# A change to a kernel

A Trainium2 kernel in raw Bass. Each change is traced through the code before it is run; then its result is given, and at the end why.

## The inputs

From the reference program:

~~~python
D_MODEL = 1024
BATCH = 1
SEQ = 256
DEPTH = 2
A_HEADS = 4
A_HEAD_DIM = 128
D_A = A_HEADS * A_HEAD_DIM
CHUNK = 128
B_GROUPS = 4
D_B = D_MODEL - D_A
B_CONV = 3
D_IN_AB = 2 * D_A + 3 * D_B
D_RNN = D_MODEL
LRU_HEADS = 8
LRU_HEAD_DIM = D_RNN // LRU_HEADS
C_CONV = 4
LRU_C = 8.0
N_GROUPS = 4
EXPERTS_PER_GROUP = 8
N_EXPERTS = N_GROUPS * EXPERTS_PER_GROUP
TOP_K = 2
D_EXPERT = 512
MOE_BLOCK = 128
N_EVEN = (DEPTH + 1) // 2
N_ODD = DEPTH // 2
EPS = 1e-6
POOL_WINDOWS = (2, 4, 8, 16)
POOL_GROUPS = len(POOL_WINDOWS)
POOL_GROUP_DIM = D_MODEL // 8
POOL_DIM = POOL_GROUPS * POOL_GROUP_DIM
POOL_WMAX = max(POOL_WINDOWS)
HEAD_DIM = 64
N_Q_HEADS = D_MODEL // 128
N_KV_HEADS = 2
GQA_GROUP = N_Q_HEADS // N_KV_HEADS
ATTN_DIM = N_Q_HEADS * HEAD_DIM
KV_DIM = N_KV_HEADS * HEAD_DIM
WINDOW = 128
BLOCK = 128
ROPE_THETA = 500000.0
ROT_DIM = HEAD_DIM // 4
N_BRANCHES = 2
IN_DIM = POOL_DIM + ATTN_DIM + 2 * KV_DIM + N_BRANCHES * D_MODEL
D_FF = 2816
def setup_inputs(seed=0):
    out = dict(first_inputs(seed))
    for name, value in second_inputs(seed + 1).items():
        if name != "x":
            out[name + "_2"] = value
    return out
def setup_inputs(seed=0):
    import zlib
    import numpy as np
    out = dict(_drawn_inputs(seed))
    spreads = {}
    factors = {'c_b_a': 8.0,
     'c_b_x': 5.849,
     'moe_b_rg': 4.089,
     'q_norm_2': 8.0,
     'k_norm_2': 8.0,
     'sinks_2': 46.118}
    for name, (base, spread) in spreads.items():
        noise = np.random.default_rng([zlib.crc32(name.encode()), seed]).standard_normal(out[name].shape)
        drawn = base * np.exp(spread * noise) if base else spread * noise
        out[name] = __import__('jax').numpy.asarray(drawn.astype(out[name].dtype))
    for name, factor in factors.items():
        out[name] = (out[name] * factor).astype(out[name].dtype)
    return out
~~~

## The kernel

This version passes the check below. Parts that the changes do not touch are left out, as marked.

~~~python
import numpy as np
import concourse.bass as bass
from concourse import mybir
from concourse.alu_op_type import AluOpType as ALU
F32 = mybir.dt.float32
I32 = mybir.dt.int32
BF16 = mybir.dt.bfloat16
F32R = mybir.dt.float32r
ACTF = mybir.ActivationFunctionType
X = mybir.AxisListType.X
P = 128
D = 1024
KD = D // P
T = 256
TT = T // P
# ... lines 16 to 18 left out
N_GROUPS, PER_GROUP = 4, 8
N_EXP = N_GROUPS * PER_GROUP
D_EXP = 512
FE = D_EXP // P
CAP = 32
QUAD = P // CAP
QUADS = N_EXP // QUAD
D_FF = 2816
GF = 2
# ... lines 28 to 36 left out
RING = 6
CHUNK = 256
RING_F = KD * CHUNK
EXP_F = KD * D_EXP
WORK_F = 8320
SCRATCH_F = 10080
def constant_table():
    i = np.arange(P)
    parts = [("ident", np.eye(P)), ("ones", np.ones((P, P))), ("mean", np.full((P, P), 1.0 / D))]
# ... lines 46 to 48 left out
    parts.append(("iota", np.tile(np.arange(CAP, dtype=np.float64), (P, 1))))
    parts.append(("rank_g", np.tile(N_GROUPS - np.arange(N_GROUPS), (P, 1))))
    parts.append(("rank_e", np.tile(N_EXP - np.arange(N_EXP), (P, 1))))
# ... lines 52 to 57 left out
    parts.append(("rcount", np.tile(cnt.reshape(1, -1), (P, 1))))
# ... lines 59 to 61 left out
    where, at = {}, 0
    for name, v in parts:
        where[name] = (at, v.shape[1])
        at += v.shape[1]
    return where, np.concatenate([v for _, v in parts], axis=1).astype(np.float32)
def small_layout():
    cols = [("norm_mix_g", 2 * KD), ("norm_ffn_g", 2 * KD), ("norm_final_g", KD),
# ... lines 69 to 73 left out
    where, at = {}, 0
    for name, n in cols:
        where[name] = (at, n)
        at += n
    return where, at
def dense_chunks():
    def cols(n, l, c0, w=CHUNK):
        return lambda f: of_rows(f(n, l)[:, c0:c0 + w])
# ... lines 82 to 85 left out
    def heads_of(n, l):
        return lambda f: f(n, l).swapaxes(0, 1).reshape(P, -1)
# ... lines 88 to 96 stand in the diff
    ffn_order = [("g", 0), ("u", 0), ("g", 1), ("u", 1)]
    for n in range(N_GRP):
        ffn_order += [("d", n)] + ([("g", n + 2), ("u", n + 2)] if n + 2 < N_GRP else [])
    for l in range(2):
        for s, w in ((f"f1{l}", "w_ffn1"), (f"m{l}", None), (f"f2{l}", "w_ffn2")):
# ... lines 102 to 108 stand in the diff
            chunks += [((s, "wp", c), cols("w_pool_branch_2", l, c * 512, 512), False) for c in range(2)]
            chunks += [((s, "wa", c), attn_rows("w_attn_branch_2", l, c * 512), False) for c in range(2)]
            chunks += [((s, 13 + c), cols("w_out_2", l, c * CHUNK), True) for c in range(4)]
    return chunks
class Signal:
    def __init__(self, nc, name, known, step=1):
        self.sem, self.step, self.n = nc.alloc_semaphore(name), step, 0
        self.name, self.known, self.at = name, known.get(name), {}
    def up(self, *event):
        self.n += self.step
        self.at[event] = self.n
        return self.sem
    def value(self, event):
        return self.step if self.known is None else self.known[event]
class Waiting:
    def __init__(self, e):
        self.e, self.seen = e, {}
    def wait_ge(self, signal, *event):
        value = signal.value(event)
        if self.seen.get(signal.name, 0) < value:
            self.seen[signal.name] = value
            self.e.wait_ge(signal.sem, value)
def build(nc, a, out, known):
    G, V, S, TE = nc.gpsimd, nc.vector, nc.scalar, nc.tensor
    PE, ACT, DVE, POOL, SP = (Waiting(e) for e in (nc.tensor, nc.scalar, nc.vector, nc.gpsimd, nc.sync))
    mm = nc.tensor.matmul
    signals = []
    def signal(name, step=1):
        s = Signal(nc, name, known, step)
        signals.append(s)
        return s
    products = signal("products")
    rounded = signal("rounded")
    acted = signal("acted")
    remainder = signal("remainder")
    vec = signal("vec")
    pooled = signal("pooled")
    consts_loaded, small_loaded, rows_loaded = (signal(n, 16) for n in ("consts_loaded", "small_loaded", "rows_loaded"))
    x_loaded = [signal(f"x{i}_loaded", 16) for i in range(2)]
    routers_loaded, ws_loaded, stored = (signal(n, 16) for n in ("routers_loaded", "ws_loaded", "stored"))
    dense_loaded = [signal(f"dense{s}_loaded", 16) for s in range(RING)]
    matrix_loaded = [signal(f"matrix{s}_loaded", 16) for s in range(RING)]
    tail_loaded = [[signal(f"tail{x}{f}_loaded", 16) for f in range(4)] for x in range(2)]
    extra_loaded = [signal(f"extra{s}_loaded", 16) for s in range(3)]
    cw, _ = constant_table()
    sw, n_small = small_layout()
    n_const = sum(n for _, n in cw.values())
    base = (nc.sbuf_base + 63) // 64 * 64
# ... lines 157 to 162 left out
    def k_view(ap, n):
        return ap.rearrange("p (k n) -> p k n", n=n)
    consts, _ = place("consts", n_const)
    small, _ = place("small", n_small)
    xflat, _ = place("xT", KD * T)
    hflat, _ = place("hT", KD * T)
    xT, hT = k_view(xflat, T), k_view(hflat, T)
    work, work_at = place("work", WORK_F)
    rinv, _ = place("rinv", T + 8)
    root_inverse, rinv, of_token = rinv, rinv[:, 0:T], rinv[:, T:T + TT]
    both = [place(n, KD)[0] for n in ("gain_both", "gain_squared")]
    most_tokens, _ = place("most_tokens", 2, I32)
    zeros, _ = place("zeros", 256, F32)
    zeros = nc.alloc_sbuf_tensor_at("zeros16", [P, 512], BF16, offset=_)[:, :]
    probe, _ = place("probe", 1)
    n_route = KD * (N_GROUPS + N_EXP)
    routers, _ = place("routers", 2 * n_route)
# ... lines 180 to 193 left out
    scratch, _ = place("scratch", SCRATCH_F, F32, ring3_at + 16 * GF * T)
    ps = nc.alloc_psum_tensor("ps", [P, 8, 512], F32)
    bank = [ps[:, b, :] for b in range(8)]
    again_done = {(l, tag): (nc.alloc_semaphore(f"pe_{tag}{l}"), nc.alloc_semaphore(f"act_{tag}{l}"),
# ... lines 198 to 207 left out
    def view(m, at, n, w=T):
        return m[:, at:at + n * w].rearrange("p (k t) -> p k t", k=n)
# ... lines 210 to 267 left out
    chunks = dense_chunks()
    order = [key for key, _, _ in chunks]
    place_of = {key: n % RING for n, key in enumerate(order)}
# ... lines 271 to 277 stand in the diff
        if key[1] == "d":
            return ap[:, f * D:(f + 1) * D]
        return k_view(ap, CHUNK)[:, :, f * P:(f + 1) * P]
    def half_of(key, f, j):
        ap = w_halves[turn[key] % 2][j][:, f * D:(f + 1) * D]
        return ap if key[1] == "d" else k_view(ap, P)
# ... lines 284 to 289 left out
    before = dict(zip(STAGES, ["in"] + STAGES))
    GAIN = {"ab": small_of("norm_mix_g", 0, KD), "moe0": small_of("norm_ffn_g", 0, KD),
# ... lines 292 to 305 left out
    def x_event(s, q):
        p = before[s]
        if p == "in":
            return (x_loaded[q // 2],)
        return (vec, "mx", int(p[3]), QUADS - 1, q) if p.startswith("moe") else (vec, "x", p, q)
    def over_tiles(row):
        return row.unsqueeze(1).to_broadcast([P, 2, T])
    def seq(ins, *event):
        ins.then_inc(vec.up(*event), 1)
        DVE.e.wait_ge(vec.sem, vec.n)
        DVE.seen[vec.name] = vec.n
    def pool_seq(ins, *event):
        ins.then_inc(pooled.up(*event), 1)
# ... lines 319 to 324 stand in the diff
    N_MATRIX = 2 * QUADS * RING
# ... lines 326 to 332 stand in the diff
                break
            if taken[n] not in spare or len(taken) <= N_MATRIX - 9:
                taken.append(taken[n])
        last, after = {}, []
        for n, where in enumerate(taken):
            after.append(last.get(where))
            last[where] = n
        return taken, after, last
    PLACES = [places(l) for l in range(2)]
    def matrix_event(l, pr, s):
        ring, i = PLACES[l][0][pr * RING + s]
        at = {"a": 0, "b": 3, "x": 6}[ring] + i
        return (expert_ring + extra)[at], (matrix_loaded + extra_loaded)[at]
    FURTHER = [expert_ring[0:3] + expert_ring[4:6] + [extra[EXTRA[l][1][0] // 2]] for l in range(2)]
    def read_by(l, n):
        pr, s = divmod(n, RING)
        return ("gu", l, pr, s // 2) if s < 4 else ("down", l, pr)
    def last_of(l, *where):
        return read_by(l, PLACES[l][2][where])
    PT_BANK = (0, 1, 4, 5, 6, 7)
    BRANCH_BANK = ((2, 3, 0, 1), (4, 5, 6, 7))
    def pe_program(_):
        emptied = [()] * 8
        def claim(b, *by):
# ... lines 357 to 362 stand in the diff
            return mm(o, w[1], x[0], start=False, stop=stop, **kw)
        def square_mean(s, b):
            claim(b, acted, "rms", s)
            PE.wait_ge(vec if s in ("ab", "lru") else pooled, "ss", s)
            mm(bank[b][:, 0:T], C("mean"), square_sum[:, 0:T], start=True, stop=False)
            ins = mm(bank[b][:, 0:T], C("mean"), square_sum[:, T:2 * T], start=False, stop=True)
# ... lines 369 to 377 left out
        def tile_products(key, b, ready, x=h_halves, ks=range(KD)):
            w = weights(key)
            for f in range(2):
                PE.wait_ge(remainder, key, f)
                for n, k in enumerate(ks):
                    PE.wait_ge(*ready(k))
                    ins = triple(bank[b][:, f * T:(f + 1) * T], [v[:, f, k, :] for v in w],
                                 [v[:, k, :] for v in x], n == 0, n == KD - 1)
                ins.then_inc(products.up(key, f), 1)
        def token_products(key, b, s):
            w = weights(key)
            PE.wait_ge(remainder, key, 1)
            for tt in range(TT):
                for k in range(KD):
                    PE.wait_ge(remainder, "h", s, k)
                    ins = triple(bank[b][:, tt * CHUNK:(tt + 1) * CHUNK],
                                 [h[:, k, tt * P:(tt + 1) * P] for h in h_halves],
                                 [v[:, :, k, :] for v in w], k == 0, k == KD - 1)
            ins.then_inc(products.up(key, 1), 1)
        def h_of(s):
            return lambda k: (remainder, "h", s, k)
# ... lines 399 to 426 left out
        def sums_of_tokens(s, q):
# ... lines 428 to 433 left out
            x = k_view(square_sum, T) if q == 2 else pair(squares_of_moe, 3)
            for tt in range(TT):
                for j in range(2):
                    ins = mm(bank[5 * tt][:, 0:1], x[:, j, tt * P:(tt + 1) * P], C("mean")[:, 0:1],
                             start=q == 2 and j == 0, stop=q == 3 and j == 1)
# ... lines 439 to 447 stand in the diff
            for j, b in enumerate((3, 4, 5, 6, 7, 1, 3, 4)):
                claim(b, vec, *out_of[j])
                tile_products(("ab", 2 + j), b, h_of("ab"))
                if j == 1:
                    PE.wait_ge(vec, "ws", NA - 1)
                    claim(2, acted, "wsT")
# ... lines 454 to 466 left out
        def lru():
            wa, wx = (k_view(slot(("lru", n))[:, 0:KD * P], P) for n in ("c_w_a", "c_w_x"))
            def gates(g):
                for m in range(2):
                    claim(2 + m, acted, "tanh", g, m)
                    for f in range(2):
                        h = 2 * g + f
                        PE.wait_ge(vec, "xr", h)
                        ins = mm(bank[2 + m][:, f * T:(f + 1) * T], (wa, wx)[m][:, h, :], lru_xr[:, h, :], start=True, stop=True)
# ... lines 476 to 482 stand in the diff
                PE.wait_ge(dense_loaded[place_of["lru", n]], "lru", n)
            for j in range(4):
                if j < 2:
                    gates(j)
                elif j == 2:
# ... lines 488 to 490 left out
                tile_products(("lru", 4 + j), 4 + j, h_of("lru"))
            project("lru", 8, lambda k: (remainder, "gy", k // 2))
        def as_loaded(key, b, ready, x):
            w = k_view(slot(key), CHUNK)
            PE.wait_ge(dense_loaded[place_of[key]], *key)
            for f in range(2):
                for k in range(KD):
# ... lines 498 to 503 stand in the diff
                claim(1 + b, acted, "h_tok", l, b)
# ... lines 505 to 516 left out
            mm(b7[:, 2 * N_EXP:3 * N_EXP], C("ones"), chosen[:, 1, :], start=False, stop=True).then_inc(
# ... lines 518 to 531 left out
        def gate_up(pr, m, matrix, ks=range(KD)):
            half = D_EXP // 2
            for k in ks:
                for x in range(2):
                    w = k_view(matrix[x], D_EXP)
                    for hf in range(2):
                        c = (2 * x + hf) * CAP
                        ins = mm(bank[2 + pr][c:c + CAP, m * half:(m + 1) * half],
                                 xs[:, k, (2 * pr + x) * CAP:(2 * pr + x + 1) * CAP],
                                 w[:, k, hf * half:(hf + 1) * half], start=k == 0, stop=k == KD - 1)
            return ins
        def down_pair(pr, matrix, fs=range(FE)):
# ... lines 544 to 561 left out
        def quad(l, qd):
# ... lines 563 to 567 left out
            claim(5, acted, "spread", l, qd)
            PE.wait_ge(vec, "pick_g", l, qd)
            transposes(5, pick_g).then_inc(products.up("pickT", l, qd), 1)
            PE.wait_ge(acted, "xs", l, qd)
            PE.wait_ge(vec, "xs", l, qd)
# ... lines 573 to 578 stand in the diff
                        PE.wait_ge(event, l, 2 * qd + pr, 2 * m + x)
                        matrix.append(where)
                    if 2 * qd + pr + m == 0:
                        gate_up(pr, m, matrix, range(KD // 2)).then_inc(products.up("gu", l, 0, 0, "half"), 1)
                        gate_up(pr, m, matrix, range(KD // 2, KD)).then_inc(products.up("gu", l, 0, 0), 1)
                        continue
                    gate_up(pr, m, matrix).then_inc(products.up("gu", l, 2 * qd + pr, m), 1)
# ... lines 586 to 595 left out
                matrix = []
                for x in range(2):
                    where, event = matrix_event(l, 2 * qd + pr, 4 + x)
                    PE.wait_ge(event, l, 2 * qd + pr, 4 + x)
                    matrix.append(where)
                down_pair(pr, matrix).then_inc(products.up("down", l, 2 * qd + pr), 1)
            PE.wait_ge(acted, "y", l, qd)
            PE.wait_ge(vec, "y", l, qd)
            PE.wait_ge(acted, "spread", l, qd)
# ... lines 605 to 610 stand in the diff
                for x in range(2):
                    PE.wait_ge(tail_loaded[x][f], l)
                ins = down_pair(pr, [where for where, _ in matrix], [f])
            ins.then_inc(products.up("down", l, LAST_PAIR), 1)
        def again(l, most):
            with TE.If(most > CAP):
                TE.wait_ge(vec.sem, vec.value(("mx", l, QUADS - 1, 3)))
# ... lines 618 to 620 left out
        def further(l, tag, passes):
            fp, fa, fv, fm, _ = again_done[l, tag]
            with TE.Fori(0, passes) as p:
                with TE.Fori(0, QUADS) as g:
# ... lines 625 to 631 left out
                    for pr in range(2):
# ... lines 633 to 635 left out
                        gate_up(pr, 1, FURTHER[l][2:4]).then_inc(fp, 1)
# ... lines 637 to 642 left out
                    for q, b in enumerate((5, 0, 1, 4)):
                        ins = combine(b, q)
                    ins.then_inc(fp, 1)
                    TE.wait_ge(fv, it * 14 + 14)
# ... lines 647 to 653 stand in the diff
                    square_mean(s, 3)
            def down(g):
# ... lines 656 to 672 left out
            PE.wait_ge(vec, "zeros")
# ... lines 674 to 779 left out
        if key in (("ab", 0), ("ab", 1)) or (key[0][0] == "m" and key[1] in (0, 1, 2)):
# ... lines 781 to 784 left out
    def act_program(_):
# ... lines 786 to 791 left out
        def hi(key, halves=(0, 1)):
            ACT.wait_ge(dense_loaded[place_of[key]], *key)
            for f in halves:
                if turn[key] >= 2:
                    ACT.wait_ge(products, *used(halved[turn[key] - 2], f))
                if key[0] in ("lru", "f10"):
                    ACT.wait_ge(products, *last_of(0 if key[0] == "lru" else 1, "b", turn[key] % 2))
                S.copy(half_of(key, f, 0), tile_of(slot(key), key, f)).then_inc(rounded.up(key, f), 1)
        def square_for_tokens(s, q):
            if q == 0:
                table(ACTF.Sqrt)
            ACT.wait_ge(*x_event(s, q))
            S.activation(pair(squares_of_moe, q), pair(xT, q), ACTF.Square).then_inc(acted.up("sq", s, q), 1)
        def gained(s, q):
            ACT.wait_ge(*x_event(s, q))
            if s == "lru":
                ACT.wait_ge(products, *last_of(0, "b", 2))
            elif s == "f10":
                ACT.wait_ge(products, *last_of(1, "b", 2))
                ACT.wait_ge(vec, "gain_both")
            elif halves_free[s]:
                ACT.wait_ge(products, *halves_free[s])
# ... lines 814 to 819 stand in the diff
            elif s != "ab":
                ACT.wait_ge(products, "ms", before[s])
            for q in range(4):
                S.activation(pair(hT, q), pair(xT, q), ACTF.Square).then_inc(acted.up("sq", s, q), 1)
        def rms_later(s, b):
            ACT.wait_ge(products, "ms", s)
# ... lines 826 to 836 stand in the diff
            hi(("ab", 2))
            rms_later("ab", 0)
            hi(("ab", 3))
            ACT.wait_ge(vec, "rinv", "ab")
            for j in range(2):
                ACT.wait_ge(products, ("ab", j), 1)
                for tt in range(TT):
                    c = slice(j * CHUNK, (j + 1) * CHUNK)
                    ins = S.activation(v_tok_ab[:, tt, c], bank[1 + j][:, tt * CHUNK:(tt + 1) * CHUNK], ACTF.Gelu_apprx_tanh,
                                       scale=of_token[:, tt:tt + 1], accum_out=ab_stat[:, 2 * tt + j:2 * tt + j + 1])
                ins.then_inc(acted.up("v", j), 1)
            for j in range(2):
                hi(("ab", 4 + j))
                ACT.wait_ge(vec, "us", j)
                S.activation(pair(ab_y, j), pair(ab_y, j), ACTF.Gelu_apprx_tanh).then_inc(acted.up("u", j), 1)
# ... lines 852 to 861 left out
            S.activation(ab_stat[:, 8:10], ab_stat[:, 8:10], ACTF.Sqrt).then_inc(acted.up("std"), 1)
# ... lines 863 to 870 left out
        def project(s, first, ahead):
            after = after_of(s)
            for j in range(4):
                if j:
                    (gained if after in LATER else square_for_tokens)(after, j - 1)
                if j < len(ahead):
                    hi(ahead[j])
            (gained if after in LATER else square_for_tokens)(after, 3)
# ... lines 879 to 887 stand in the diff
            rms_later("lru", 3)
            hi(("lru", 3))
            def first_tap(j):
                ACT.wait_ge(vec, "xr_in", j)
                for c in (2 * j, 2 * j + 1):
                    ins = S.activation(lru_xr[:, c, :], lru_pad[:, c, 0:T], ACTF.Identity, bias=small_of("c_conv_b", c, 1),
                                       scale=small_of("c_conv_w", c, 1))
                ins.then_inc(acted.up("tap", j), 1)
            def gates(g):
# ... lines 897 to 916 left out
                S.activation(pair(lru_xr, g), pair(lru_ra, g), ACTF.Square).then_inc(acted.up("ra_squared", g), 1)
# ... lines 918 to 940 left out
        def moe(l):
# ... lines 942 to 947 left out
            for b in range(4):
                ACT.wait_ge(products, "h_tok", s, b)
                S.activation(h_tok[:, 4 * b * P:4 * (b + 1) * P], bank[1 + b], ACTF.Copy,
                             scale=of_token[:, b // 2:b // 2 + 1]).then_inc(acted.up("h_tok", l, b), 1)
# ... lines 952 to 954 left out
            S.activation(g, g, ACTF.Exp).then_inc(acted.up("exp_g", l), 1)
            ACT.wait_ge(vec, "second", l)
            S.activation(gmx[:, :, 4:5], gmx[:, :, 4:5], ACTF.Exp).then_inc(acted.up("exp_e", l), 1)
            if l == 0:
                ACT.wait_ge(vec, "lam")
                S.activation(lru_cst[:, 1, :], lru_cst[:, 2, :], ACTF.Exp).then_inc(acted.up("lam"), 1)
# ... lines 961 to 968 left out
        def quad(l, qd):
            ACT.wait_ge(products, "gather", l, qd, 0)
            if qd:
                ACT.wait_ge(products, "gu", l, 2 * qd - 1, 1)
# ... lines 973 to 977 left out
            for pr in range(2):
                ACT.wait_ge(products, "gu", l, 2 * qd + pr, 1)
# ... lines 980 to 987 stand in the diff
            with S.If(most > CAP):
                S.wait_ge(vec.sem, vec.value(("mx", l, QUADS - 1, 3)))
# ... lines 990 to 992 left out
        def further(l, tag, passes):
            fp, fa, fv, _, _ = again_done[l, tag]
            with S.Fori(0, passes) as p:
                with S.Fori(0, QUADS) as g:
# ... lines 997 to 1005 left out
                    S.copy(y_slots[:, 0:512], bank[6]).then_inc(fa, 1)
# ... lines 1007 to 1016 stand in the diff
            def hid_hi(n):
# ... lines 1018 to 1043 left out
        def rms_final():
            ACT.wait_ge(vec, "mean_of")
            S.activation(mean_of, mean_of, ACTF.Sqrt, bias=C("eps")).then_inc(acted.up("rms_final"), 1)
# ... lines 1047 to 1053 left out
        def heads_of(s, j):
            ACT.wait_ge(products, (s, j), 1)
            for tt in range(TT):
# ... lines 1057 to 1060 left out
                else:
                    S.activation(qk[:, tt, N_Q:U, :].rearrange("p u c -> p (u c)"), src[:, 0:P], ACTF.Copy,
                                 scale=of_token[:, tt:tt + 1])
# ... lines 1064 to 1121 left out
    def dve_program(_):
        def lo(key, halves=(0, 1)):
            for f in halves:
                DVE.wait_ge(rounded, key, f)
                V.tensor_tensor(half_of(key, f, 1), tile_of(slot(key), key, f), half_of(key, f, 0).bitcast(F32),
                                ALU.subtract).then_inc(remainder.up(key, f), 1)
        def lo_pair(event, halves, src, q):
            DVE.wait_ge(rounded, *event)
            V.tensor_tensor(pair(halves[1], q), pair(src, q), pair(halves[0], q).bitcast(F32),
                            ALU.subtract).then_inc(remainder.up(*event), 1)
        def less(s, q):
            for k in (2 * q, 2 * q + 1):
                DVE.wait_ge(rounded, "h", s, k)
                DVE.wait_ge(*x_event(s, q))
# ... lines 1136 to 1141 left out
        def add_to_x(s, q, b, scale):
# ... lines 1143 to 1145 left out
            V.scalar_tensor_tensor(xs_, bank[b], scale, xs_, ALU.mult, ALU.add).then_inc(vec.up("x", s, q), 1)
        def project(s, first, ahead, scale):
            for j in range(4):
# ... lines 1149 to 1154 left out
                else:
                    for k in (2 * j, 2 * j + 1):
                        DVE.wait_ge(vec, "x", s, j)
                        V.tensor_scalar(hT[:, k, :], xT[:, k, :], GAIN[after_of(s)][:, k:k + 1], None, ALU.mult).then_inc(
                            vec.up("h", after_of(s), k), 1)
        def entry():
            V.memset(zeros[:, :], 0.0).then_inc(vec.up("zeros"), 1)
            DVE.wait_ge(small_loaded)
            V.tensor_tensor(both[0], FINAL, small_of("ln_ffn1_2", 0, KD), ALU.mult).then_inc(vec.up("gain_both"), 1)
# ... lines 1164 to 1173 stand in the diff
                DVE.wait_ge(acted, "sq", "ab", q)
                seq(V.tensor_tensor(square_sum, square_sum, hflat[:, 2 * q * T:2 * (q + 1) * T], ALU.add),
                    *(("ss", "ab") if q == 3 else ()))
            V.memset(ab_gx[:, :, 0:PAD_B], 0.0).then_inc(vec.up("edge"), 1)
            lo(("ab", 2))
# ... lines 1179 to 1186 left out
            for j, b in enumerate((3, 4)):
# ... lines 1188 to 1190 left out
                if j == 0:
                    DVE.wait_ge(acted, "v", 1)
                    parts = ab_stat[:, 0:4].rearrange("p (a j) -> p a j", j=2)
# ... lines 1194 to 1241 left out
        def decay():
# ... lines 1243 to 1257 left out
            seq(V.tensor_scalar(lru_cst[:, 0, :], pol, 4.0, None, ALU.mult))
            seq(V.tensor_scalar(lru_cst[:, 1, :], pol, -4.0, None, ALU.mult))
# ... lines 1260 to 1268 stand in the diff
                DVE.wait_ge(acted, "sq", "lru", q)
                seq(V.tensor_tensor(square_sum, square_sum, hflat[:, 2 * q * T:2 * (q + 1) * T], ALU.add),
                    *(("ss", "lru") if q == 3 else ()))
            lo(("lru", 2))
# ... lines 1273 to 1415 left out
        def quad(l, qd):
# ... lines 1417 to 1430 left out
            if qd:
                DVE.wait_ge(products, "gu", l, 2 * qd - 1, 1)
            V.tensor_copy(xs[:, 4:8, :].rearrange("p k c -> p (k c)"), bank[1]).then_inc(vec.up("xs", l, qd), 1)
            for pr in range(2):
# ... lines 1435 to 1438 left out
                DVE.wait_ge(products, "hidT", l, qd, pr)
# ... lines 1440 to 1447 stand in the diff
            V.tensor_copy(y_slots[:, 512:1024], bank[7]).then_inc(vec.up("y", l, qd), 1)
            for q, b in enumerate((5, 0, 1, 4)):
# ... lines 1450 to 1453 left out
        def again(l, most):
            with V.If(most > CAP):
                V.wait_ge(vec.sem, vec.value(("mx", l, QUADS - 1, 3)))
# ... lines 1457 to 1459 left out
        def further(l, tag, passes):
            fp, fa, fv, _, shift = again_done[l, tag]
# ... lines 1462 to 1486 left out
        def final_squares():
            DVE.wait_ge(vec, "gain_squared")
            for k in range(KD):
                DVE.wait_ge(acted, "sq", "f10", k // 2)
# ... lines 1491 to 1496 left out
        def mean_final():
            DVE.wait_ge(acted, "rms", "f10")
# ... lines 1499 to 1501 left out
        def scale_final():
            DVE.wait_ge(acted, "rms_final")
            seq(V.reciprocal(rinv, mean_of))
            seq(V.tensor_tensor(rinv, rinv, rinv_final, ALU.mult), "rinv", "f10")
        def x_final():
            for k in range(KD):
                V.scalar_tensor_tensor(xT[:, k, :], xT[:, k, :], FINAL[:, k:k + 1], rinv_final, ALU.mult, ALU.mult).then_inc(
# ... lines 1509 to 1517 stand in the diff
                if n >= 2:
# ... lines 1519 to 1521 left out
                V.tensor_tensor(two(to), two(bank[b]), over_tiles(rinv), ALU.mult).then_inc(vec.up(kind, s, n), 1)
# ... lines 1523 to 1726 left out
    def sp_program(_):
# ... lines 1728 to 1730 left out
        def dense_load(n):
            key = order[n]
            if n >= RING:
                old = order[n - RING]
                if old in splits:
                    SP.wait_ge(remainder, old, 1)
                elif old in AS_LOADED:
                    SP.wait_ge(products, old, 1)
                elif old[0] == "lru":
                    SP.wait_ge(products, "gate", 3, 1)
                elif old[1] == "pool_w":
                    SP.wait_ge(products, "poolY", old[0])
                else:
                    SP.wait_ge(products, "branch", old[0], 0 if old[1] == "wp" else 1, 2 * old[2] + 1)
            s = dense_loaded[n % RING]
            s.n += 16
            sync.dma_start(dense_ring[n % RING], a["dense"][n]).then_inc(s.sem, 16)
            s.at[key] = s.n
        def matrix_source(l, pr, s):
            e, m = 2 * pr + s % 2 + l * N_EXP, s // 2
            return a[("moe_w_gate", "moe_w_up", "moe_w_down")[m]][e]
        def matrix(l, pr, s):
            dst, event = matrix_event(l, pr, s)
            sync.dma_start(dst, matrix_source(l, pr, s)).then_inc(event.up(l, pr, s), 16)
        def piece(l, n, i, parts):
            pr, s = divmod(n, RING)
            dst, event = matrix_event(l, pr, s)
            c = slice(i * EXP_F // parts, (i + 1) * EXP_F // parts)
            said = tail_loaded[s - 4][i].up(l) if parts == FE else event.up(l, pr, s, *(() if i == parts - 1 else (i,)))
            sync.dma_start(dst[:, c], matrix_source(l, pr, s)[:, c]).then_inc(said, 16)
        def experts(l, first, last):
            for n in range(first, last):
                old = PLACES[l][1][n]
                if old == 0:
                    for i in range(2):
# ... lines 1766 to 1778 stand in the diff
        def next_chunks(l, first, last):
            for n in range(first, last):
                SP.wait_ge(products, *last_of(l, "x", n % RING // 2))
                s = dense_loaded[n % RING]
# ... lines 1783 to 1785 left out
        def again(l, most):
            with sync.If(most > CAP):
                sync.wait_ge(vec.sem, vec.value(("mx", l, QUADS - 1, 3)))
# ... lines 1789 to 1791 left out
        def further(l, tag, passes):
            fp, fa, fv, fm, _ = again_done[l, tag]
# ... lines 1794 to 1796 left out
            with sync.Fori(0, passes) as p:
                with sync.Fori(0, QUADS) as g:
# ... lines 1799 to 1804 left out
                            sync.dma_start(FURTHER[l][s], source(g * QUAD + 2 * pr + s % 2, s // 2)).then_inc(fm[s], 16)
                    sync.wait_ge(fv, it * 14 + 14)
# ... lines 1807 to 1816 stand in the diff
        load(ws_rows.rearrange("p h t -> p (h t)"), a["a_ws"], ws_loaded)
        load(small[:, n_cols:], a["small"][:, n_cols:], rows_loaded)
        for n in range(3, RING):
            dense_load(n)
# ... lines 1821 to 1823 left out
        for l in range(2):
# ... lines 1825 to 1828 left out
            for i, both in enumerate(EXTRA[l]):
                for d in both:
                    old = [k for k in order[:last] if place_of[k] == d][-1]
                    SP.wait_ge(products if old in AS_LOADED else remainder, old, 1)
                experts(l, 3 + i, 4 + i)
            SP.wait_ge(products, ("ab", 13) if l == 0 else ("lru", 11), 1)
            experts(l, 6, N_MATRIX)
            next_chunks(l, done, done + 2)
            SP.wait_ge(vec, "flag", l)
# ... lines 1838 to 1840 left out
            if l == 0:
                for i in range(3):
                    SP.wait_ge(products, *last_of(0, "a", i))
# ... lines 1844 to 1846 left out
        for q in range(4):
            SP.wait_ge(vec, "x", "f21", q)
# ... lines 1849 to 1859 left out
def lay_out(inputs):
# ... lines 1861 to 1863 left out
    parts = [col(f(n)) for n in ("norm_mix_g", "norm_ffn_g", "norm_final_g", "b_conv_w", "c_conv_w", "c_conv_b",
# ... lines 1865 to 1878 left out
    chunks = dense_chunks()
    dense = np.zeros((len(chunks), P, RING_F), np.float32)
    for i, (_, layout, _) in enumerate(chunks):
# ... lines 1882 to 1885 left out
def make(arrays, new_core):
    values = {}
    for _ in range(2):
        nc = new_core()
        aps = {n: nc.dram_tensor("in_" + n, v.shape, mybir.dt.from_np(v.dtype), kind="ExternalInput").ap()
               for n, v in arrays.items()}
        out = nc.dram_tensor("out", (P, KD * T), F32, kind="ExternalOutput").ap()
        values = build(nc, aps, out, values)
# ... lines 1894 to 1901 left out
~~~

## The check

Each version is built for the chip and then run in the instruction-level simulator with its race detector on. The run must end, and the outputs must be finite and agree with the reference within bounds. A version can fail by a data race, a semaphore race, a deadlock, NaN or inf, wrong values, a read of memory that it has not written, or a refusal by the build. The simulator fills memory that was never written with NaN and refuses most reads of bytes that still belong to an earlier tile.

## Change 1, to the kernel above

~~~diff
--- before.py
+++ after.py
@@ -88,9 +88,9 @@
     def attn_rows(n, l, c0):
         return lambda f: f(n, l)[:, c0:c0 + 512].reshape(2, 4, HD, 512).swapaxes(1, 2).reshape(P, -1)
     chunks = []
-    chunks += [(("ab", j), cols("ab_w_in", 0, c * CHUNK), True) for j, c in enumerate((2, 3, 0, 1, 6, 7, 8, 9, 4, 5))]
+    chunks += [(("ab", j), cols("ab_w_in", 0, c * CHUNK), j > 0) for j, c in enumerate((2, 3, 0, 1, 6, 7, 8, 9, 4, 5))]
     chunks += [(("ab", 10 + c), cols("ab_w_out", 0, c * CHUNK), True) for c in range(4)]
-    chunks += [(("lru", c), cols("c_w_in", 0, (4 + c) * CHUNK), True) for c in range(4)]
+    chunks += [(("lru", c), cols("c_w_in", 0, (4 + c) * CHUNK), c > 0) for c in range(4)]
     chunks += [(("lru", n), heads_of(n, 0), False) for n in ("c_w_a", "c_w_x")]
     chunks += [(("lru", 4 + c), cols("c_w_in", 0, c * CHUNK), True) for c in range(4)]
     chunks += [(("lru", 8 + c), cols("c_w_out", 0, c * CHUNK), c >= 2) for c in range(4)]
@@ -102,7 +102,7 @@
             if w:
                 for kind, g in ffn_order:
                     piece = rows(w + "_down_2", l, g) if kind == "d" else cols(w + "_gu_2", l, g * CHUNK + (D_FF if kind == "u" else 0))
-                    chunks.append(((s, kind, g), piece, True))
+                    chunks.append(((s, kind, g), piece, (s, kind, g) != ("f10", "g", 0)))
                 continue
             chunks += [((s, j), cols("w_in_2", l, c * CHUNK), True) for j, c in enumerate([2, 3, 4, 0, 1] + list(range(5, 13)))]
             chunks.append(((s, "pool_w"), heads_of("pool_w_2", l), False))
@@ -271,7 +271,9 @@
     halved = [key for key, _, split in chunks if split]
     turn = {key: n for n, key in enumerate(halved)}
     splits = set(halved)
-    AS_LOADED = [key for key, _, split in chunks if key in [("lru", 8 + c) for c in range(4)] and not split]
+    FIRST = {"ab": ("ab", 0), "lru": ("lru", 0), "f10": ("f10", "g", 0)}
+    AS_LOADED = [key for key, _, split in chunks
+                 if key in [*FIRST.values()] + [("lru", 8 + c) for c in range(4)] and not split]
     def slot(key):
         return dense_ring[place_of[key]]
     def tile_of(ap, key, f):
@@ -319,6 +321,7 @@
         POOL.e.wait_ge(pooled.sem, pooled.n)
     def pair(ap, q):
         return ap[:, 2 * q:2 * q + 2, :]
+    whole_h = view(work, 0, KD)
     def two(b):
         return b.rearrange("p (f t) -> p f t", f=2)
     EXTRA = [((2, 3), (4, 5), (0, 1)), ((4, 5), (0, 1), (2, 3))]
@@ -326,7 +329,7 @@
     LAST_PAIR = 2 * QUADS - 1
     def places(l):
         x3 = [("x", pair_of[0] // 2) for pair_of in EXTRA[l]]
-        spare = [("b", 0), ("b", 2), x3[0]]
+        spare = [("b", turn[("f10", "u", 0) if l else ("lru", 1)] % 2), ("b", 2), x3[0]]
         taken = [("a", i) for i in range(3)] + x3 + [("b", i) for i in range(3)]
         for n in range(N_MATRIX):
             if len(taken) == N_MATRIX:
@@ -357,6 +360,11 @@
             if emptied[b]:
                 PE.wait_ge(*emptied[b])
             emptied[b] = by
+        def keep_awake(n, b):
+            if emptied[b]:
+                PE.wait_ge(*emptied[b])
+            for _ in range(n):
+                mm(bank[b], zeros[:, 0:P], zeros[:, :], start=True, stop=True)
         def triple(o, w, x, start, stop, **kw):
             mm(o, w[0], x[0], start=start, stop=False, **kw)
             mm(o, w[0], x[1], start=False, stop=False, **kw)
@@ -439,9 +447,12 @@
                 if q == 3:
                     ins.then_inc(products.up("ms", s, tt), 1)
         def ab():
-            for j in range(2):
-                claim(1 + j, acted, "v", j)
-                token_products(("ab", j), 1 + j, "ab")
+            PE.wait_ge(vec, "zeros")
+            keep_awake(16, 7)
+            claim(1, acted, "v", 0)
+            first_token_products(("ab", 0), 1)
+            claim(2, acted, "v", 1)
+            token_products(("ab", 1), 2, "ab")
             PE.wait_ge(consts_loaded)
             square_mean("ab", 0)
             out_of = [("us", 0), ("us", 1), ("gc", 0), ("gc", 1), ("gx", 0), ("gx", 1), ("yb", 0), ("yb", 1)]
@@ -476,7 +487,10 @@
                     ins.then_inc(products.up("gate", g, m), 1)
             for j, b in enumerate((0, 1, 2, 0)):
                 claim(b, vec, "xr_in", j)
-                tile_products(("lru", j), b, h_of("lru"))
+                if j:
+                    tile_products(("lru", j), b, h_of("lru"))
+                else:
+                    first_products("lru", b)
                 if j == 1:
                     square_mean("lru", 3)
             for n in ("c_w_a", "c_w_x"):
@@ -498,6 +512,17 @@
                     PE.wait_ge(*ready(k))
                     ins = mm(bank[b][:, f * T:(f + 1) * T], w[:, k, f * P:(f + 1) * P], x[:, k, :], start=k == 0, stop=k == KD - 1)
                 ins.then_inc(products.up(key, f), 1)
+        def first_products(s, b):
+            as_loaded(FIRST[s], b, lambda k: (acted, "whole", s, k), whole_h)
+        def first_token_products(key, b):
+            w = k_view(slot(key), CHUNK)
+            PE.wait_ge(dense_loaded[place_of[key]], *key)
+            for tt in range(TT):
+                for k in range(KD):
+                    PE.wait_ge(acted, "whole", "ab", k)
+                    ins = mm(bank[b][:, tt * CHUNK:(tt + 1) * CHUNK], whole_h[:, k, tt * P:(tt + 1) * P], w[:, k, :],
+                             start=k == 0, stop=k == KD - 1)
+            ins.then_inc(products.up(key, 1), 1)
         def moe(l):
             s = f"moe{l}"
             for b in range(4):
@@ -573,6 +598,9 @@
             for pr in range(2):
                 claim(2 + pr, vec, "hid", l, qd, pr)
                 for m in range(2):
+                    if 2 * qd + pr == LAST_PAIR and m == 1:
+                        last_up(l, pr)
+                        continue
                     matrix = []
                     for x in range(2):
                         where, event = matrix_event(l, 2 * qd + pr, 2 * m + x)
@@ -605,6 +633,13 @@
             for q, b in enumerate((5, 0, 1, 4)):
                 claim(b, vec, "mx", l, qd, q)
                 combine(b, q).then_inc(products.up("comb", l, qd, q), 1)
+        def last_up(l, pr):
+            matrix = [matrix_event(l, LAST_PAIR, 2 + x) for x in range(2)]
+            for i in range(2):
+                for x in range(2):
+                    PE.wait_ge(matrix[x][1], l, LAST_PAIR, 2 + x, *(() if i else (0,)))
+                ins = gate_up(pr, 1, [where for where, _ in matrix], range(i * KD // 2, (i + 1) * KD // 2))
+            ins.then_inc(products.up("gu", l, LAST_PAIR, 1), 1)
         def last_down(l, pr):
             matrix = [matrix_event(l, LAST_PAIR, 4 + x) for x in range(2)]
             for f in range(FE):
@@ -647,7 +682,10 @@
         def ffn(s):
             def gate_up_of(g):
                 claim(2 * (g % 2), vec, "gate", s, g)
-                tile_products((s, "g", g), 2 * (g % 2), h_of(s))
+                if (s, "g", g) in AS_LOADED:
+                    first_products(s, 2 * (g % 2))
+                else:
+                    tile_products((s, "g", g), 2 * (g % 2), h_of(s))
                 claim(2 * (g % 2) + 1, vec, "up", s, g)
                 tile_products((s, "u", g), 2 * (g % 2) + 1, h_of(s))
                 if g == 0:
@@ -814,6 +852,13 @@
             for k in (2 * q, 2 * q + 1):
                 S.activation(h_halves[0][:, k, :], xT[:, k, :], ACTF.Copy, scale=GAIN[s][:, k:k + 1]).then_inc(
                     rounded.up("h", s, k), 1)
+        def whole(s):
+            for k in range(KD):
+                ACT.wait_ge(*x_event(s, k // 2))
+                if s == "f10":
+                    ACT.wait_ge(vec, "gain_both")
+                S.activation(whole_h[:, k, :], xT[:, k, :], ACTF.Copy, scale=GAIN[s][:, k:k + 1]).then_inc(
+                    acted.up("whole", s, k), 1)
         def squares(s):
             if s in hT_free:
                 ACT.wait_ge(*hT_free[s])
@@ -826,11 +871,11 @@
             n = T + TT if s in AS_COLUMNS else T
             S.activation(root[:, 0:n], bank[b][:, 0:n], ACTF.Sqrt, bias=C("eps")).then_inc(acted.up("rms", s), 1)
         def ab():
-            hi(("ab", 0))
             ACT.wait_ge(small_loaded)
+            whole("ab")
+            hi(("ab", 1))
             for q in range(4):
                 gained("ab", q)
-            hi(("ab", 1))
             ACT.wait_ge(consts_loaded)
             table(ACTF.Sqrt)
             squares("ab")
@@ -879,9 +924,10 @@
             if after in LATER:
                 squares(after)
         def lru():
+            whole("lru")
+            hi(("lru", 1))
             for q in range(4):
                 gained("lru", q)
-            hi(("lru", 1))
             table(ACTF.Sqrt)
             squares("lru")
             hi(("lru", 2))
@@ -980,8 +1026,6 @@
                 if qd:
                     ACT.wait_ge(vec, "hid", l, qd - 1, pr)
                 silu_of(pr).then_inc(acted.up("silu", l, qd, pr), 1)
-            if qd == QUADS - 1:
-                hi(("f10", "g", 0) if l else ("lru", 0))
             ACT.wait_ge(products, "down", l, 2 * qd + 1)
             S.copy(y_slots[:, 0:512], bank[6]).then_inc(acted.up("y", l, qd), 1)
         def again(l, most):
@@ -1007,10 +1051,12 @@
                     S.wait_ge(fv, it * 14 + 14)
         def ffn(s):
             if s == "f10":
+                whole(s)
+            hi((s, "u", 0))
+            if s == "f10":
                 for q in range(4):
                     gained(s, q)
                 squares(s)
-            hi((s, "u", 0))
             def silu(n):
                 ACT.wait_ge(vec, "gate", s, n)
                 S.activation(silu_f[n % 2], silu_f[n % 2], ACTF.Silu).then_inc(acted.up("silu", s, n), 1)
@@ -1164,10 +1210,9 @@
             V.tensor_tensor(both[1], FINAL, FINAL, ALU.mult).then_inc(vec.up("gain_squared"), 1)
             lambdas()
         def ab():
-            lo(("ab", 0))
+            lo(("ab", 1))
             for q in range(4):
                 less("ab", q)
-            lo(("ab", 1))
             DVE.wait_ge(acted, "sq", "ab", 1)
             seq(V.tensor_tensor(square_sum, hflat[:, 0:2 * T], hflat[:, 2 * T:4 * T], ALU.add))
             for q in (2, 3):
@@ -1260,9 +1305,10 @@
             seq(V.tensor_scalar(lru_cst[:, 4, :], small_of("c_b_a"), 0.5, None, ALU.mult))
             seq(V.tensor_scalar(lru_cst[:, 5, :], small_of("c_b_x"), 0.5, None, ALU.mult), "half_b")
         def lru():
+            lo(("lru", 1), (0,))
             for q in range(4):
                 less("lru", q)
-            lo(("lru", 1))
+            lo(("lru", 1), (1,))
             DVE.wait_ge(acted, "sq", "lru", 1)
             seq(V.tensor_tensor(square_sum, hflat[:, 0:2 * T], hflat[:, 2 * T:4 * T], ALU.add))
             for q in (2, 3):
@@ -1440,8 +1486,6 @@
                 if qd:
                     DVE.wait_ge(products, "down", l, 2 * (qd - 1) + pr)
                 V.tensor_copy(hidT[pr], bank[4][:, 0:2 * P]).then_inc(vec.up("hidT", l, qd, pr), 1)
-            if qd == QUADS - 1:
-                lo(("f10", "g", 0) if l else ("lru", 0))
             DVE.wait_ge(products, "down", l, 2 * qd + 1)
             if qd:
                 DVE.wait_ge(products, "comb", l, qd - 1, 3)
@@ -1509,9 +1553,12 @@
                     vec.up("x_final", k), 1)
         def ffn(s):
             if s == "f10":
+                lo((s, "u", 0), (0,))
                 for q in range(4):
                     less(s, q)
-            lo((s, "u", 0))
+                lo((s, "u", 0), (1,))
+            else:
+                lo((s, "u", 0))
             def scaled(kind, n):
                 b, to = 2 * (n % 2) + (kind == "up"), (silu_f if kind == "gate" else hid_f)[n % 2]
                 DVE.wait_ge(products, (s, kind[0], n), 1)
@@ -1766,13 +1813,19 @@
                         SP.wait_ge(products, "gu", l, 0, 0, *(() if i else ("half",)))
                         for m in (n, n + 1):
                             piece(l, m, i, 2)
+                elif n == N_MATRIX - 4:
+                    for m in (n, n + 1):
+                        SP.wait_ge(products, *read_by(l, PLACES[l][1][m]))
+                    for i in range(2):
+                        for m in (n, n + 1):
+                            piece(l, m, i, 2)
                 elif n == N_MATRIX - 2:
                     for m in (n, n + 1):
                         SP.wait_ge(products, *read_by(l, PLACES[l][1][m]))
                     for f in range(FE):
                         for m in (n, n + 1):
                             piece(l, m, f, FE)
-                elif old != 1 and n != N_MATRIX - 1:
+                elif old != 1 and n not in (N_MATRIX - 3, N_MATRIX - 1):
                     if old is not None:
                         SP.wait_ge(products, *read_by(l, old))
                     matrix(l, n // RING, n % RING)
@@ -1807,10 +1860,10 @@
                     sync.sem_inc(turns, 1)
         n_cols = sw["a_ws_b"][0]
         load(small[:, 0:n_cols], a["small"][:, 0:n_cols], small_loaded)
-        dense_load(0)
         for i in range(2):
             c = slice(i * KD * T // 2, (i + 1) * KD * T // 2)
             load(xflat[:, c], a["x"][:, c], x_loaded[i])
+        dense_load(0)
         dense_load(1)
         load(consts, a["consts"], consts_loaded)
         dense_load(2)
~~~

### Trace

1. Hunks in order.
 - `dense_chunks`: ("ab",0), ("lru",0) and ("f10","g",0) stop being split.
 - `AS_LOADED` gains those three through `FIRST`.
 - `whole_h = view(work, 0, KD)`: work columns 0 to 2047, fp32.
 - `places`: the first spare `b` slot follows `turn`.
 - `keep_awake`: 16 products into bank 7.
 - `ab`, `lru`, `ffn` on PE: the first chunk is multiplied unsplit, from `whole_h`; signals `products`.
 - `quad`/`last_up`: the last pair's up product is taken in two k halves, waiting on the matrix semaphores.
 - ACT: `whole` (signals `acted`), reordered `hi`, the `hi` in the last `quad` removed.
 - DVE: `lo` reordered, the `lo` in the last `quad` removed.
 - SP: matrices N_MATRIX-4 and N_MATRIX-3 are loaded in two pieces each; `dense_load(0)` comes after x.

2. Turn parity. Halved keys are now ab 1..13 (turns 0..12), then ("lru",1) at turn 13, odd. lru adds 3+4+2 keys, so ("f10","u",0) has turn 22, even. The spare is therefore ("b",1) for l=0 and ("b",0) for l=1. `hi` waits `last_of(0, "b", turn[key] % 2)`, which names the same slots. This closes.

3. `places`, by hand. QUADS = 8 and N_MATRIX = 2*8*6 = 96. The first 88 entries cycle over a0 a1 a2 x0 x1 x2 b0 b1 b2. For l=0 the spares b1, b2, x0 are skipped from n=79, giving 88 a0, 89 a1, 90 a2, 91 x1, 92 x2, 93 b0, 94 a0, 95 a1. Entries 92 and 93 have s = 2 and 3 of pair 15, the up matrices. Their previous users are 86 and 87, read by ("gu",0,14,1). Entries 94 and 95 follow 88 and 89, read by ("down",0,14), which needs neither 94 nor 95.

4. Can SP and PE wait on each other here? SP issues 92/93 after gu of pair 14, m=1. PE reaches `last_up` after that product and the gate product of pair 15 (90, 91, issued earlier). The elif skips 93 and 95 as separate loads: `n not in (N_MATRIX - 3, N_MATRIX - 1)`. No cycle shows.

5. Unsplit release. Does an old dense slot still get a release event? `dense_load` asks `old in splits` first, then `SP.wait_ge(products, old, 1)`. `first_token_products` ends with `products.up(key, 1)` and `as_loaded` ends each f with `products.up(key, f)`. The event exists in all three cases.

6. `keep_awake(16, 7)`. zeros is a [P,512] BF16 view, and PE waits `vec, "zeros"`, signalled by the first memset in `entry`. The moving width is 512 and the fp32 result fills exactly one 2 KiB bank. Later bank 7 users are PE writes too, in program order. Closed by the wait.

7. `whole_h` producers. `whole("ab")` runs after `small_loaded` and waits `x_loaded[q // 2]` per k; f10 adds `gain_both`. PE waits `acted, "whole", s, k` per k. So every byte is written before its read. What else lives in work columns 0 to 2047 stands in lines left out, so overlap with the edge memset or a late `combine` cannot be settled.

8. Removed `hi`/`lo` in the last quad. ("lru",1) is rounded by `hi` in `lru()`, before `gained`; DVE's `lo(("lru", 1), (0,))` waits `rounded`. The second half follows `less`, and PE takes chunk 1 after chunk 0. f10 has the same shape with u 0. Order on ACT is whole, hi, gained, and DVE asks for lo half 0, less, lo half 1, so no inversion stalls it.

9. Semaphores of the split up matrices. For parts == 2, `piece` uses `event.up(l, pr, s, *(() if i == parts - 1 else (i,)))`, with `event` the one semaphore of the slot. The new SP branch is:
`for i in range(2):`
`for m in (n, n + 1):`
`piece(l, m, i, 2)`
with no wait between i=0 and i=1. Slot x2 at l=0 was loaded by entries 5, 14, ..., 86: ten loads, value 160. Piece 0 of entry 92 is recorded as 176 and piece 1 as 192, both on that semaphore, both in flight. Slot b0 (entries 6, ..., 87) has 160 as well, and again 176 and 192.

10. Does PE wait for the middle value? `PE.wait_ge(matrix[x][1], l, LAST_PAIR, 2 + x, *(() if i else (0,)))` at i=0 resolves to event (0,15,2,0), value 176, then reads k 0..3 of the matrix. The Trainium skill's page on DMA says that a transfer's engines each add their share separately and finish independently, and that with two DMAs in flight sharing a semaphore the first threshold may be met partly by the second's increments. So 176 can be reached by, say, ten increments of piece 0 and six of piece 1, while some of piece 0's bytes are still missing. The same page says that being on one queue does not order completions.

11. Is this already met by the earlier two-piece load? That branch (`old == 0`) loads entries 9 and 10 with `SP.wait_ge(products, "gu", ..., "half")` before each piece. Entries 9 and 10 are s = 3 and 4 of pair 1, and the printed PE waits name only the full events ("PE.wait_ge(event, l, 2 * qd + pr, 2 * m + x)"), so its middle value is not waited on there. The `last_down` split takes a separate `tail_loaded[x][f]` for each f. The new half wait is thus the first printed use of an intermediate count on a semaphore with a second DMA behind it.

12. Could a line still order piece 1 behind the half wait? SP's only waits in the new branch are on `read_by(...)` of the previous users, both before the loop. PE's half product signals nothing to SP. Nothing closes it, and the same holds at l=1, where entries 92 and 93 are x1 and x2.

13. Weighing. The ambiguous wait is issued on every schedule, in the last quad of layer 0, with both increments unordered against it. Unprinted overlaps in work remain only a possibility. A data race on the piece's bytes would be the consequence of the same wait; the wait itself is the first object to be met. The forecast is a semaphore race report at the half waits of `last_up`.

Verdict before the run: it fails with a semaphore race (chance of passing: 10 in 100).

### Result

The version failed with a semaphore race.

~~~text
SemaphoreRace: PE (I-2508) waits for semaphore $134 extra0_loaded >= 176, which can be met by SP (I-20100) (incremented it to 176) and also by SP (I-20102) (incremented it to 192): on hardware the wait may pass after either.
~~~

## Trying a fix

Steps 9 and 10 found it: `extra0_loaded` counts both pieces of matrix 92, SP's I-20100 to 176 and I-20102 to 192, so PE's half wait for 176 is ambiguous. Each first piece of 92 and 93 needs its own semaphore; entries 9 and 10 have no half wait.

~~~diff
--- before.py
+++ after.py
@@ -150,4 +150,5 @@
     matrix_loaded = [signal(f"matrix{s}_loaded", 16) for s in range(RING)]
     tail_loaded = [[signal(f"tail{x}{f}_loaded", 16) for f in range(4)] for x in range(2)]
+    half_loaded = [signal(f"half{x}_loaded", 16) for x in range(2)]
     extra_loaded = [signal(f"extra{s}_loaded", 16) for s in range(3)]
     cw, _ = constant_table()
@@ -638,5 +639,8 @@
             for i in range(2):
                 for x in range(2):
-                    PE.wait_ge(matrix[x][1], l, LAST_PAIR, 2 + x, *(() if i else (0,)))
+                    if i:
+                        PE.wait_ge(matrix[x][1], l, LAST_PAIR, 2 + x)
+                    else:
+                        PE.wait_ge(half_loaded[x], l)
                 ins = gate_up(pr, 1, [where for where, _ in matrix], range(i * KD // 2, (i + 1) * KD // 2))
             ins.then_inc(products.up("gu", l, LAST_PAIR, 1), 1)
@@ -1804,5 +1808,10 @@
             dst, event = matrix_event(l, pr, s)
             c = slice(i * EXP_F // parts, (i + 1) * EXP_F // parts)
-            said = tail_loaded[s - 4][i].up(l) if parts == FE else event.up(l, pr, s, *(() if i == parts - 1 else (i,)))
+            if parts == FE:
+                said = tail_loaded[s - 4][i].up(l)
+            elif n in (N_MATRIX - 4, N_MATRIX - 3) and i == 0:
+                said = half_loaded[s - 2].up(l)
+            else:
+                said = event.up(l, pr, s, *(() if i == parts - 1 else (i,)))
             sync.dma_start(dst[:, c], matrix_source(l, pr, s)[:, c]).then_inc(said, 16)
         def experts(l, first, last):
~~~

Each half wait now counts one transfer per layer: 16, then 32 on `half_loaded[x]`. The layer 1 piece is issued long after the layer 0 wait. The second piece alone takes the slot's semaphore to 176, with nothing behind it until later. Two more semaphores are allocated, which likely fit. The main risk is a fault that this report hid, above all an overlap of `whole_h` with other tenants of `work`, whose layout is left out. Chance of passing: 77 in 100.

The patched version passed the check.

The pass confirms the cause: each wait now counts one new DMA, and both pieces may still be in flight together, so the split load is kept and the fault is cured in the simulator (the patched version was not run on a chip). The forecast's "to 176" holds at layer 0 only; at layer 1 the slots' semaphores count on from their layer 0 totals. That `work` might overlap was a guess at left-out lines; no fault from an overlap showed.

## Why change 1 failed

An increment that a wait did not count is harmless when ordered after the wait or after the increments that it counted; the second piece was ordered after neither. Before the change each up matrix of the last pair was one DMA, awaited at its full count. A chip could compute wrong values: the Trainium skill's DMA page reports stale partitions on trn2 from this pattern, and `gate_up` could read k 0 to 3 before piece 0 had landed.

The trace in hindsight. Steps 9 and 10 decided it, and the cause is right.

Step 3, "cycle over a0 a1 a2 x0 x1 x2 b0 b1 b2", "the spares b1, b2, x0" and "91 x1, 92 x2": for l=0 `x3` is x1, x2, x0, so the skipped x spare is x1, 91 is x2 and 92 is x0, as `extra0_loaded` confirms.

Step 6, "Later bank 7 users are PE writes too": `V.tensor_copy(y_slots[:, 512:1024], bank[7])` reads it.

Step 9, "Slot x2 at l=0": it is x0; the counts hold.

Step 11, the "half" wait "before each piece": `*(() if i else ("half",))` gives it only before the pieces of i=0; those of i=1 wait for the full `("gu", l, 0, 0)`. The step's conclusion does not rest on it.

Step 12, "entries 92 and 93 are x1 and x2": at l=1 they are x0 and x1.

Step 7's overlap doubt rested on left-out lines; the patched version leaves `whole_h` untouched and passes, which settles it for the simulator only.

To carry over. When a load is split into several DMAs and a consumer begins to wait for an early piece, check whether a later piece increments the same semaphore without being ordered after that wait or after the increments that it counts; if one does, a count short of the total does not say which piece has landed.
